# Decoder step with stick-breaking attention, window pooling, MLP and embedding gate

A Trainium2 kernel in raw Bass, and a series of changes to it. Each change is traced through the code, then its result is given.

The kernel streams 120 weight tiles from DRAM through the two slots of `raw`; the scalar queue rounds each tile into a `w_hi` slot and the vector queue puts the remainder into `w_lo`, both rings of four, so that three matmuls per product recover precision. Stage one runs four head pairs of eight tiles each: queries, keys, values, pooling input and four gate tiles, with stick-breaking attention for two heads interleaved between them. The GpSimd queue masks the score diagonals in `work` and computes window means in scratch space at the end of `gates`. Mixing, output projection, MLP and embedding stages follow. Counting semaphores order the queues against one another: `full` counts finished results, `taken` counts results read out of PSUM, and `whi_done` and `wlo_done` count split weight tiles.

## The inputs

The reference program's inputs, by name, type and shape:

~~~text
x_prompt: float32 [1, 512, 1024]
x_sample: float32 [1, 32, 1024]
cache_k: float32 [1, 1, 256, 8, 64]
cache_v: float32 [1, 1, 256, 8, 64]
state_pool: float32 [1, 1, 15, 512]
p_prompt: float32 [1, 1, 512, 256]
p_sample: float32 [1, 1, 32, 256]
g_mix: float32 [1, 1024]
w_in: float32 [1, 1024, 4096]
b_gate: float32 [1, 2048]
w_pool_grp: float32 [1, 4, 128, 128]
pool_scale: float32 [1, 512]
w_pool_up: float32 [1, 512, 1024]
w_sb_up: float32 [1, 512, 1024]
w_out: float32 [1, 1024, 1024]
g_mlp: float32 [1, 1024]
w_up: float32 [1, 1024, 4096]
w_down: float32 [1, 4096, 1024]
g_ple: float32 [1, 1024]
w_ple_gate: float32 [1, 1024, 1024]
w_ple_proj: float32 [1, 256, 1024]
g_final: float32 [1024]
~~~

## The kernel

This version passes the check below. Parts that the changes do not touch are left out, as marked.

~~~python
from contextlib import ExitStack
import numpy as np
import concourse.bass as bass
from concourse import mybir
ALU = mybir.AluOpType
ACT = mybir.ActivationFunctionType
F32 = mybir.dt.float32
F32R = mybir.dt.float32r
P = 128
D_MODEL = 1024
SEQ = 512
DEC = 32
PAST = 256
TOK = SEQ + DEC
HALF = TOK // 2
HEADS = 8
DH = 64
PAIRS = HEADS * DH // P
GROUPS = 4
WINDOWS = (2, 4, 8, 16)
STATE = max(WINDOWS) - 1
D_FF = 4 * D_MODEL
PLE = 256
EPS = 1e-6
KT = D_MODEL // P
QB = SEQ // P
S1_PER = 8
POOL_SQUARES = KT // 2
T_MIX = PAIRS * S1_PER
T_OUT = T_MIX + KT
T_MLP = T_OUT + KT
CHUNKS = D_FF // D_MODEL
MLP_PER = 2 * KT
T_PLE = T_MLP + CHUNKS * MLP_PER
N_TILES = T_PLE + KT
W_RING = 4
RAW_RING = 2
AHEAD = W_RING - 1
N_GRP = T_MIX
N_VS = N_GRP + GROUPS + KT // 2
N_POOL = [N_GRP + GROUPS + m + (m >= KT // 2) for m in range(KT)]
N_ATT = N_GRP + GROUPS + KT + 1
N_OUT = N_ATT + KT
N_STAT1 = N_OUT + KT + 1
N_MLP = N_STAT1
N_STAT2 = N_MLP + CHUNKS * MLP_PER + 1
N_PLE = N_STAT2
N_STAT3 = N_PLE + 2 * KT
def mlp_result(j):
    return N_MLP + j if j else N_STAT1 - 1
def gate_result(m):
    return N_PLE + 2 * m if m else N_STAT2 - 1
Z_OFF = (0, 512, 1024, 896)
Z_LEN = tuple(SEQ - P * b for b in range(QB))
Z_COLS = sum(Z_LEN)
ZS = HEADS * DEC
PADW = STATE + SEQ + STATE + DEC
U_PROMPT = STATE
U_STATE = STATE + SEQ
U_SAMPLE = U_STATE + STATE
LOG_EXP = "natural_log_exp_and_others"
SIGMOID = "sigmoid_and_others"
def result_slot(n):
    return n % 4 if n < 4 or n >= N_ATT else n % 2
def taken_by(n):
    return n + 2 if n in (N_STAT1 - 1, N_STAT2 - 1) else n if n in (N_STAT1, N_STAT2) else n + 1
def result_before(n):
    for m in range(n - 1, -1, -1):
        if result_slot(m) == result_slot(n):
            return m
    return None
def results_by(t):
    if t < 0:
        return None
    if t < T_MIX:
        return t + 1
    if t < T_MIX + KT // 2:
        return N_POOL[2 * (t - T_MIX) + 1] + 1
    if t < T_OUT:
        return N_ATT + 2 * (t - T_MIX - KT // 2) + 2
    if t < T_MLP:
        return N_OUT + (t - T_OUT) + 1
    if t < T_PLE:
        return mlp_result(t - T_MLP) + 1
    return gate_result(t - T_PLE) + 1
def hybrid_step_kernel(nc, w_tiles, x_t, p_t, ck_t, cv, state_t, w_grp, w_ple, vecs,
                       y_t, k_t, v_t, pool_t):
    ctx = ExitStack()
    with ctx:
        def sb(name, shape, dt=F32):
            return ctx.enter_context(nc.sbuf_tensor(name, shape, dt))
        def sem(name):
            return ctx.enter_context(nc.semaphore(name))
        raw = sb("raw", [P, RAW_RING, D_MODEL])
        w_hi = sb("w_hi", [P, W_RING, KT, P], F32R)
        w_lo = sb("w_lo", [P, W_RING, KT, P], F32R)
        a_hi = sb("a_hi", [P, KT * TOK], F32R)
        a_lo = sb("a_lo", [P, KT * TOK], F32R)
        b_hi = sb("b_hi", [P, KT * TOK], F32R)
# ... lines 100 to 104 left out
        upad = sb("upad", [P, GROUPS, PADW])
        ysb = sb("ysb", [P, PAIRS, TOK])
        work = sb("work", [P, Z_COLS])
        ckt = sb("ckt", [P, PAIRS, PAST])
        cvn = sb("cvn", [P, PAST // P, HEADS * DH])
        qbd = sb("qbd", [P, PAIRS, 2 * DEC])
        kst = sb("kst", [P, PAIRS, DEC])
# ... lines 112 to 118 left out
        psum = ctx.enter_context(nc.psum_tensor("psum", [P, 8, 512], F32))
# ... lines 120 to 122 left out
        def halves(ap):
            return ap.rearrange("p (a c) -> p a c", a=2)
        def cols(buf, k, lo=0, hi=TOK):
            return buf[:, k * TOK + lo:k * TOK + hi]
        def result(n):
            s = result_slot(n)
            return psum[:, 2 * s:2 * s + 2, 0:HALF]
        def pair_result(j, i):
            return result(j if isinstance(i, int) and i == 0 else S1_PER + j)
        flat = psum[:, 4:7, :].rearrange("p a c -> p (a c)")
        z_ps = flat[:, 0:Z_COLS]
# ... lines 134 to 137 left out
        QOF, KOF, VOF, SOF, GOF = 0, TOK, 2 * TOK, 2 * TOK + SEQ, KT * TOK - GROUPS * P
        MOF = SOF + Z_COLS
        assert MOF + TOK <= GOF
        gates_flat = gates[:, :, :].rearrange("p k t -> p (k t)")
        window = [gates_flat[:, 2 * KT * TOK - n * PADW:][:, 0:PADW] for n in (1, 2)]
        def mean_part(part, g):
            return mean0[part][:, :] if g == 0 else (b_hi, b_lo)[part][:, (QOF, KOF, MOF)[g - 1]:][:, 0:TOK]
        work_s = work[:, 0:2 * ZS]
        work_s2 = work[0:DEC, 2 * ZS:3 * ZS]
        vsn = work[0:DEC, 3 * ZS:3 * ZS + HEADS * DH]
        acc = work[:, 0:TOK]
        var = work[:, TOK:2 * TOK]
        p_raw = gates[:, 0:2, :]
        wp_raw = gates[:, 2:6, 0:SEQ]
        pr_of, wp_of = 0, 2 * TOK
        taken = sem("taken")
        x_in = [sem(f"x_in{k}") for k in range(KT)]
        vec_in = sem("vec_in")
        grp_in = sem("grp_in")
        past_in = sem("past_in")
        state_in = sem("state_in")
        ple_in = sem("ple_in")
        half_in = [sem("half_in0"), sem("half_in1")]
        half_hi_done = sem("half_hi_done")
        half_lo_done = sem("half_lo_done")
        raw_in = [sem(f"raw_in{s}") for s in range(RAW_RING)]
        whi_done = sem("whi_done")
        wlo_done = sem("wlo_done")
        full = sem("full")
        const_made = sem("const_made")
        base_made = sem("base_made")
        xhi_done = sem("xhi_done")
        xlo_done = sem("xlo_done")
        pool_own = sem("pool_own")
        sq_done = sem("sq_done")
        sq_added = sem("sq_added")
        stat0 = sem("stat0")
        var_done = sem("var_done")
# ... lines 176 to 183 left out
        vlo_done = sem("vlo_done")
        kv_out = [sem("k_out"), sem("v_out")]
        z_done = sem("z_done")
        ln_done = sem("ln_done")
# ... lines 188 to 196 left out
        o_done = sem("o_done")
        y_done = sem("y_done")
        mean_done = sem("mean_done")
        mhi_done = sem("mhi_done")
        mlo_done = sem("mlo_done")
        ghi_done = sem("ghi_done")
        glo_done = sem("glo_done")
        ybhi_done = sem("ybhi_done")
        yblo_done = sem("yblo_done")
        sig_done = sem("sig_done")
# ... lines 207 to 215 left out
        psig_done = sem("psig_done")
        fin_done = sem("fin_done")
        out_done = sem("out_done")
        pool_out = sem("pool_out")
        block = ctx.enter_context(nc.Block())
        N_CONST = STATE + 1 + 5
        @block.sync
        def _(sp):
            first = (("w", 0), ("x", 0), ("x", 1), ("w", 1), ("x", 2), ("x", 3), ("x", 4), ("w", 2), ("x", 5),
                     ("x", 6), ("x", 7))
            for what, n in first:
                if what == "x":
                    sp.dma_start(xt[:, n, :], x_t[n, :, :]).then_inc(x_in[n], 16)
                elif n < 2:
                    part = slice(n * D_MODEL // 2, (n + 1) * D_MODEL // 2)
                    sp.dma_start(raw[:, 0, part], w_tiles[0, :, part]).then_inc(half_in[n], 16)
                else:
                    sp.dma_start(raw[:, 1, :], w_tiles[1, :, :]).then_inc(raw_in[1], 16)
            with sp.Fori(1, N_TILES // RAW_RING) as r:
                for s in range(RAW_RING):
                    sp.wait_ge(wlo_done, r * RAW_RING + (s - RAW_RING + 1))
                    sp.dma_start(raw[:, s, :], w_tiles[r * RAW_RING + s, :, :]).then_inc(raw_in[s], 16)
            for k in range(KT):
                sp.wait_ge(fin_done, k + 1)
                sp.dma_start(y_t[k, :, :], xt[:, k, :]).then_inc(out_done, 16)
            sp.wait_ge(out_done, 16 * KT)
        @block.gpsimd
        def _(pool):
            pool.memset(ident[:, :], 0.0).then_inc(base_made, 1)
            pool.memset(work[:, 0:P], -1.0).then_inc(base_made, 1)
            pool.memset(work[:, P:2 * P], -1.0).then_inc(base_made, 1)
# ... lines 247 to 257 left out
            def link(ins):
                pool_own_count[0] += 1
                ins.then_inc(pool_own, 1)
                pool.wait_ge(pool_own, pool_own_count[0])
# ... lines 262 to 271 left out
            def window_sums(g):
                pool.wait_ge(taken, 4 + g * S1_PER)
                if g == 0:
                    pool.wait_ge(state_in, 16)
                u = upad[:, g, :]
                pool.dma_start(pool_t[0, :, g, :], u[:, U_STATE - STATE:U_STATE]).then_inc(pool_out, 16)
                pool.dma_start(pool_t[1, :, g, :], u[:, PADW - STATE:PADW]).then_inc(pool_out, 16)
                src, lo, reach = u, 0, 1
                for level in range(WINDOWS[g].bit_length() - 1):
                    dst = window[level % 2]
                    link(pool.tensor_tensor(dst[:, lo + reach:PADW], src[:, lo + reach:PADW],
                                            src[:, lo:PADW - reach], ALU.add))
                    src, lo, reach = dst, lo + reach, 2 * reach
                return src
            def window_mean(g, src):
                w, u = WINDOWS[g], upad[:, g, :]
                early = src[:, U_PROMPT:U_PROMPT + w]
                full_sum, mean = src[:, U_PROMPT + w:PADW], src[:, U_PROMPT:PADW]
                pool.tensor_scalar(full_sum, full_sum, 1.0 / w, None, ALU.mult)
                link(pool.tensor_tensor(early, early, invc[:, 0:w], ALU.mult))
                pool.wait_ge(pool_out, 32 * (g + 1))
                pool.tensor_tensor(u[:, U_PROMPT:PADW], mean, u[:, U_PROMPT:PADW], ALU.subtract)\
                    .then_inc(mean_done, 1)
            def mask_diagonals(done):
                for b in range(QB):
                    d = work[:, Z_OFF[b]:Z_OFF[b] + P]
                    pool.affine_select(out=d, in_=d, compare_op=ALU.is_gt, fill=0.0,
                                       base=0, pattern=[[1, P]], channel_multiplier=-1).then_inc(done, 1)
            for g in range(HEADS):
                pool.wait_ge(sp_done, g + 1)
                mask_diagonals(spm_done)
                if g % 2 == 0:
                    sums = window_sums(g // 2)
                if g == HEADS - 2:
                    window_mean(g // 2, sums)
                pool.wait_ge(prob_done, g + 1)
                mask_diagonals(pm_done)
                if g % 2 == 0 and g != HEADS - 2:
                    window_mean(g // 2, sums)
            new = work_s2.rearrange("p (h q) -> p h q", h=HEADS)
            for ready, done in ((sp_done, spm_done), (prob_done, pm_done)):
                pool.wait_ge(ready, HEADS + 1)
                pool.affine_select(out=new, in_=new, compare_op=ALU.is_gt, fill=0.0,
                                   base=0, pattern=[[0, HEADS], [1, DEC]], channel_multiplier=-1).then_inc(done, 1)
        @block.scalar
        def _(act):
            act.dma_start(vec[:, :], vecs).then_inc(vec_in, 16)
            def split(t, i=0, per=0, left=None):
                if left is None:
                    left = results_by(t - W_RING)
                s = t % W_RING
                act.wait_ge(raw_in[t % RAW_RING], 16 * (t // RAW_RING + t % RAW_RING) + i * (16 * per // RAW_RING))
                if left is not None:
                    act.wait_ge(full, left + i * per)
                act.activation(w_hi[:, s, :, :].rearrange("p k c -> p (k c)"), raw[:, t % RAW_RING, :],
                               ACT.Copy).then_inc(whi_done, 1)
            def input_hi(k, g):
                act.activation(cols(a_hi, k), xt[:, k, :], ACT.Copy, scale=g[:, k:k + 1]).then_inc(xhi_done, 1)
            def square(k, n0):
                if k >= 2:
                    act.wait_ge(sq_added, n0 + k - 1)
                act.activation(ev[:, 1 + k % 2, 0:TOK], xt[:, k, :], ACT.Square).then_inc(sq_done, 1)
            def root(nth):
                act.activation(ev[:, 1, 0:TOK], var, ACT.Ln).then_inc(log_done, 1)
                act.wait_ge(log_done, nth)
                act.activation(ev[:, 1, 0:TOK], ev[:, 1, 0:TOK], ACT.Exp, scale=-0.5).then_inc(root_done, 1)
            def tables(name):
                act.preload_act_table_set(name)
            def half(n, done):
                part = slice(n * D_MODEL // 2, (n + 1) * D_MODEL // 2)
                act.wait_ge(half_in[n], 16)
                act.activation(w_hi[:, 0, :, :].rearrange("p k c -> p (k c)")[:, part], raw[:, 0, part],
                               ACT.Copy).then_inc(done, 1)
            tables(LOG_EXP)
            half(0, half_hi_done)
            act.wait_ge(vec_in, 16)
            for k in range(KT):
                act.wait_ge(x_in[k], 16)
                input_hi(k, g_mix)
                if k == 1:
                    half(1, whi_done)
                if k == 4:
                    split(1)
            act.dma_start(ev[:, 0, 0:GROUPS * P], w_grp).then_inc(grp_in, 16)
            act.dma_start(upad[:, :, U_STATE:U_SAMPLE], state_t).then_inc(state_in, 16)
            for k in range(POOL_SQUARES, KT):
# ... lines 358 to 360 left out
            act.wait_ge(grp_in, 16)
            act.activation(b_hi[:, GOF:GOF + GROUPS * P], ev[:, 0, 0:GROUPS * P], ACT.Copy).then_inc(ghi_done, 1)
            split(3)
            act.wait_ge(var_done, 1)
            root(1)
            def chain(hh, i):
                g = 2 * i + hh
                act.wait_ge(z_done, g + 1)
                act.activation(work[:, :], z_ps, ACT.Abs).then_inc(act_own, 1)
                act.wait_ge(act_own, 2 * g + 1)
                act.activation(work[:, :], work[:, :], ACT.Exp, scale=-1.0).then_inc(act_own, 1)
                act.wait_ge(act_own, 2 * g + 2)
                act.activation(work[:, :], work[:, :], ACT.Ln, bias=1.0).then_inc(ln_done, 1)
            def stick_hi(hh, i):
                g = 2 * i + hh
                act.wait_ge(spm_done, g * QB + QB)
                act.activation(b_hi[:, SOF:SOF + Z_COLS], work[:, :], ACT.Copy).then_inc(shi_done, 1)
            def prob(hh, i):
                g = 2 * i + hh
                act.wait_ge(c_done, g + 1)
                act.activation(work[:, :], z_ps, ACT.Exp).then_inc(prob_done, 1)
            def prob_hi(hh, i):
                g = 2 * i + hh
                act.wait_ge(pm_done, g * QB + QB)
                act.activation(b_hi[:, SOF:SOF + Z_COLS], work[:, :], ACT.Copy).then_inc(phi_done, 1)
            def mean_hi(g):
                act.wait_ge(mean_done, g + 1)
                out = mean_part(0, g)
                act.activation(out[:, 0:SEQ], upad[:, g, U_PROMPT:U_STATE], ACT.Copy)
                act.activation(out[:, SEQ:TOK], upad[:, g, U_SAMPLE:PADW], ACT.Copy).then_inc(mhi_done, 1)
            def sigmoid(m):
                act.activation(gates[:, m, :], gates[:, m, :], ACT.Sigmoid,
                               bias=bgate[:, m:m + 1]).then_inc(sig_done, 1)
            def pair(i):
                first = isinstance(i, int) and i == 0
                last = isinstance(i, int) and i == PAIRS - 1
                if not first:
                    split(AHEAD + 0, i, S1_PER, 0)
                act.wait_ge(taken, 1 + i * S1_PER)
                act.activation(b_hi[:, QOF:QOF + TOK], ev[:, 0, 0:TOK], ACT.Copy).then_inc(qkhi_done, 1)
                split(AHEAD + 1, i, S1_PER, 1)
                act.wait_ge(taken, 2 + i * S1_PER)
                act.activation(b_hi[:, KOF:KOF + TOK], ev[:, 1, 0:TOK], ACT.Copy).then_inc(qkhi_done, 1)
                act.dma_start(k_t[i, :, :], ev[:, 1, 0:TOK]).then_inc(kv_out[0], 16)
                if not first:
                    prob(1, i - 1)
                split(AHEAD + 2, i, S1_PER, 2)
                if not first:
                    prob_hi(1, i - 1)
                chain(0, i)
                split(AHEAD + 3, i, S1_PER, 3)
                stick_hi(0, i)
                act.wait_ge(taken, 3 + i * S1_PER)
                act.dma_start(v_t[i, :, :], ev[:, 2, 0:TOK]).then_inc(kv_out[1], 16)
                act.wait_ge(vt_done, i + 1)
                act.activation(b_hi[:, VOF:VOF + SEQ], o_ps, ACT.Copy).then_inc(vhi_done, 1)
                split(AHEAD + 4, i, S1_PER, 4)
                if last:
                    tables(SIGMOID)
                    for m in range(KT):
                        sigmoid(m)
                    tables(LOG_EXP)
                    mean_hi(0)
                split(AHEAD + 5, i, S1_PER, 5)
# ... lines 425 to 437 left out
            act.dma_start(cvn[:, :, :], cv).then_inc(past_in, 16)
            with act.Fori(1, PAIRS - 1) as i:
                pair(i)
            pair(PAIRS - 1)
            def group_hi(g):
                act.wait_ge(full, N_GRP + g + 1)
                act.activation(halves(cols(a_hi, PAIRS + g)), result(N_GRP + g), ACT.Copy,
                               scale=pscale[:, g:g + 1]).then_inc(ghi_done, 1)
            for g in range(GROUPS):
                group_hi(g)
            split(T_MIX + AHEAD)
            split(T_MIX + 1 + AHEAD)
            prob(1, PAIRS - 1)
            prob_hi(1, PAIRS - 1)
            split(T_MIX + 2 + AHEAD)
            act.wait_ge(y_done, HEADS)
            av = a_hi[:, 0:PAIRS * TOK].rearrange("p (k t) -> p k t", k=PAIRS)
            act.activation(av[:, :, 0:SEQ], ysb[:, :, 0:SEQ], ACT.Copy).then_inc(ybhi_done, 1)
            act.wait_ge(z_done, HEADS + 1)
            act.wait_ge(plo_done, HEADS)
            act.activation(work_s, zs_ps, ACT.Abs).then_inc(act_own, 1)
            act.activation(work_s2, zs2_ps, ACT.Abs).then_inc(act_own, 1)
            act.wait_ge(act_own, 2 * HEADS + 2)
            act.activation(work_s, work_s, ACT.Exp, scale=-1.0).then_inc(act_own, 1)
            act.activation(work_s2, work_s2, ACT.Exp, scale=-1.0).then_inc(act_own, 1)
            act.wait_ge(act_own, 2 * HEADS + 4)
            act.activation(work_s, work_s, ACT.Ln, bias=1.0).then_inc(act_own, 1)
            act.activation(work_s2, work_s2, ACT.Ln, bias=1.0).then_inc(ln_done, 1)
            split(T_MIX + 3 + AHEAD)
            act.wait_ge(c_done, HEADS + 1)
            act.activation(work_s, zs_ps, ACT.Exp).then_inc(act_own, 1)
            act.activation(work_s2, zs2_ps, ACT.Exp).then_inc(prob_done, 1)
            tables(SIGMOID)
            act.wait_ge(y_done, HEADS + 2)
            act.activation(av[:, :, SEQ:TOK], ysb[:, :, SEQ:TOK], ACT.Copy).then_inc(ybhi_done, 1)
            act.wait_ge(taken, T_MIX)
            for m in range(KT):
                sigmoid(KT + m)
            for m in range(KT):
                if m % 2 == 0:
                    split(T_MIX + KT // 2 + m // 2 + AHEAD)
                act.wait_ge(mix_done, m + 1)
                act.activation(cols(b_hi, m), gates[:, m, :], ACT.Copy).then_inc(bhi_done, 1)
            tables(LOG_EXP)
            act.wait_ge(blo_done, KT)
            act.dma_start(p_raw, p_t).then_inc(ple_in, 16)
            act.dma_start(wp_raw, w_ple).then_inc(ple_in, 16)
            for m in range(KT):
                split(T_OUT + m + AHEAD)
                act.wait_ge(taken, N_OUT + m + 1)
                input_hi(m, g_mlp)
                square(m, KT)
            def mlp(c, j, last=False):
                split(T_MLP + j + AHEAD, c, MLP_PER, mlp_result(j - 1) + 1 if j else None)
                if isinstance(c, int) and c == 0 and j == 0:
                    act.wait_ge(taken, taken_by(N_STAT1))
                    root(2)
                if j % MLP_PER < KT:
                    k = j % MLP_PER
                    act.wait_ge(h_done, c * KT + (j // MLP_PER * KT + k + 1))
                    act.activation(cols(b_hi, k), work[:, (k % 2) * TOK:(k % 2 + 1) * TOK],
                                   ACT.Copy).then_inc(hhi_done, 1)
                elif last:
                    m = j - KT
# ... lines 502 to 511 left out
            act.activation(b_hi[:, pr_of:pr_of + 2 * TOK].rearrange("p (k t) -> p k t", k=2), p_raw,
                           ACT.Copy).then_inc(pt_done, 1)
            act.activation(b_hi[:, wp_of:wp_of + 4 * SEQ].rearrange("p (k t) -> p k t", k=4), wp_raw,
                           ACT.Copy).then_inc(pt_done, 1)
            act.wait_ge(taken, taken_by(N_STAT2))
            root(3)
            tables(SIGMOID)
            for m in range(KT):
                if T_PLE + m + AHEAD < N_TILES:
# ... lines 521 to 523 left out
                if m == KT - 1:
                    tables(LOG_EXP)
                act.wait_ge(res_done, m + 1)
                square(m, 3 * KT)
            act.wait_ge(taken, taken_by(N_STAT3))
            root(4)
            act.wait_ge(pool_out, 32)
            for s in kv_out:
                act.wait_ge(s, 16 * PAIRS)
        @block.tensor
        def _(pe):
            def product(out, hi, lo, rhi, rlo, first, last, check=True):
                pe.matmul(out, hi, rhi, start=first, stop=False, skip_group_check=True)
                pe.matmul(out, hi, rlo, start=False, stop=False, skip_group_check=True)
                return pe.matmul(out, lo, rhi, start=False, stop=last, skip_group_check=True)
            def take(n, i=0, per=0):
                before = result_before(n) if isinstance(i, int) and i == 0 else n - 2
                if before is not None:
                    pe.wait_ge(taken, taken_by(before) + i * per)
            def dense(base, s, ks, acts, ready=None, weights_ready=None):
                for q, (k, wk) in enumerate(ks):
                    if ready is not None:
                        pe.wait_ge(*ready(k))
                    if weights_ready is not None and k % (KT // 2) == 0:
                        pe.wait_ge(*weights_ready(k))
                    hi, lo = acts
# ... lines 550 to 560 left out
            def weights(t, i=0, per=0):
                pe.wait_ge(wlo_done, t + 1 + i * per)
            ALL = [(k, k) for k in range(KT)]
            A = (a_hi, a_lo)
            B = (b_hi, b_lo)
            def tile(j, i):
                weights(j, i, S1_PER)
                take(j, i, S1_PER)
                dense(pair_result(j, i), j % W_RING, ALL, A).then_inc(full, 1)
            def stats(n):
                out = psum[:, 6:8, 0:HALF] if n is None else result(n)
                for h in range(2):
                    mm = pe.matmul(out[:, h, :], negone[:, :].bitcast(F32), acc[:, h * HALF:(h + 1) * HALF],
                                   start=True, stop=True)
                return mm
            def scores(hh, i):
                r = slice(DH * hh, DH * hh + DH)
                if hh == 0:
                    pe.wait_ge(qklo_done, 2 * i + 2)
                for b in range(QB):
                    z = z_ps[:, Z_OFF[b]:Z_OFF[b] + Z_LEN[b]]
                    keys = slice(KOF + P * b, KOF + P * (b + 1))
                    qs = slice(QOF + P * b, QOF + SEQ)
                    mm = product(z, b_hi[r, keys], b_lo[r, keys], b_hi[r, qs], b_lo[r, qs], b != 3, b != 1)
                mm.then_inc(z_done, 1)
            def sums(hh, i):
                g = 2 * i + hh
                pe.wait_ge(slo_done, g + 1)
                for b in range(QB):
                    for c in range(b, QB):
                        lhs = negtri if c == b else negone
                        z = z_ps[:, Z_OFF[b] + P * (c - b):Z_OFF[b] + Z_LEN[b]]
                        for part in (b_hi, b_lo):
                            mm = pe.matmul(z, lhs[:, :], part[:, SOF + Z_OFF[c]:SOF + Z_OFF[c] + Z_LEN[c]],
                                           start=False, stop=(c == QB - 1), skip_group_check=True)
                mm.then_inc(c_done, 1)
            def outputs(hh, i):
# ... lines 598 to 601 left out
                else:
                    pe.wait_ge(y_done, g)
                for b in range(QB):
                    vs = slice(VOF + P * b, VOF + P * (b + 1))
# ... lines 606 to 609 left out
            def v_rows(i):
                pe.wait_ge(taken, 3 + i * S1_PER)
                if not (isinstance(i, int) and i == 0):
                    pe.wait_ge(y_done, 2 * i)
                for b in range(QB):
                    mm = pe.transpose(o_ps[:, P * b:P * (b + 1)], ev[:, 2, P * b:P * (b + 1)], ident[:, :])
                mm.then_inc(vt_done, 1)
# ... lines 617 to 628 left out
            def pool_part(m):
                t, n = T_MIX + m // 2, N_POOL[m]
                weights(t)
                take(n)
                dense(result(n), t % W_RING, [(PAIRS + k, m % 2 * 4 + k) for k in range(4)], A,
                      (lambda k: (taken, N_GRP + 1 + k - PAIRS)) if m == 0 else None).then_inc(full, 1)
            def pair(i):
                first = isinstance(i, int) and i == 0
# ... lines 637 to 642 left out
                if first:
                    pe.wait_ge(const_made, N_CONST)
                    pe.wait_ge(sq_added, KT)
                    stats(None).then_inc(stat0, 1)
                else:
                    sums(1, i - 1)
# ... lines 649 to 693 left out
            pool_part(5)
            pe.wait_ge(spm_done, HEADS * QB + 1)
            tri, one = negtri[:, :].bitcast(F32), negone[:, :].bitcast(F32)
            for b in range(2):
# ... lines 698 to 704 left out
            pool_part(6)
            pe.wait_ge(pm_done, HEADS * QB + 1)
            pe.wait_ge(taken, N_VS + 1)
            for p in range(PAIRS):
# ... lines 709 to 724 left out
            for m in range(KT):
# ... lines 726 to 728 left out
                dense(result(n), t % W_RING, ALL, B,
                      (lambda k: (blo_done, k + 1)) if m == 0 else None).then_inc(full, 1)
            def mlp(c, j):
                t, n, up = T_MLP + j, mlp_result(j), j % MLP_PER < KT
# ... lines 733 to 752 left out
            for m in range(KT):
# ... lines 754 to 756 left out
                dense(result(n), t % W_RING, ALL, A,
                      (lambda k: (xlo_done, 2 * KT + k + 1)) if m == 0 else None).then_inc(full, 1)
                if m == 0:
                    take(N_STAT2)
# ... lines 761 to 776 left out
        def _(dve):
            own = [0]
            def link(ins):
                own[0] += 1
                ins.then_inc(dve_own, 1)
                dve.wait_ge(dve_own, own[0])
            def split(t, i=0, per=0):
                s = t % W_RING
                dve.wait_ge(whi_done, t + 1 + i * per)
                dve.tensor_tensor(w_lo[:, s, :, :].rearrange("p k c -> p (k c)"), raw[:, t % RAW_RING, :],
                                  w_hi[:, s, :, :].rearrange("p k c -> p (k c)"), ALU.subtract).then_inc(wlo_done, 1)
            def input_lo(k, g, n0):
                dve.wait_ge(xhi_done, n0 + k + 1)
                dve.scalar_tensor_tensor(out=cols(a_lo, k), in0=xt[:, k, :], scalar=g[:, k:k + 1],
                                         in1=cols(a_hi, k), op0=ALU.mult, op1=ALU.subtract).then_inc(xlo_done, 1)
            def add_square(k, n0):
                dve.wait_ge(sq_done, n0 - POOL_SQUARES + k + 1)
                e = ev[:, 1 + k % 2, 0:TOK]
                if k == 0:
                    dve.tensor_copy(acc, e).then_inc(sq_added, 1)
                else:
                    dve.wait_ge(sq_added, n0 + k)
                    dve.tensor_tensor(acc, acc, e, ALU.add).then_inc(sq_added, 1)
            def embeddings_lo():
                dve.wait_ge(pt_done, 2)
                dve.tensor_tensor(b_lo[:, pr_of:pr_of + 2 * TOK].rearrange("p (k t) -> p k t", k=2), p_raw,
                                  b_hi[:, pr_of:pr_of + 2 * TOK].rearrange("p (k t) -> p k t", k=2),
                                  ALU.subtract).then_inc(ptlo_done, 1)
                dve.tensor_tensor(b_lo[:, wp_of:wp_of + 4 * SEQ].rearrange("p (k t) -> p k t", k=4), wp_raw,
                                  b_hi[:, wp_of:wp_of + 4 * SEQ].rearrange("p (k t) -> p k t", k=4),
                                  ALU.subtract).then_inc(ptlo_done, 1)
            def inverse_rms(sums, nth, signal):
                dve.tensor_scalar(halves(var), sums, -1.0 / D_MODEL, EPS, ALU.mult, ALU.add).then_inc(signal, 1)
                dve.wait_ge(root_done, nth)
                r, t = ev[:, 1, 0:TOK], ev[:, 2, 0:TOK]
                link(dve.scalar_tensor_tensor(out=t, in0=r, scalar=-0.5, in1=r, op0=ALU.mult, op1=ALU.mult))
                link(dve.tensor_tensor(t, t, var, ALU.mult))
                link(dve.scalar_tensor_tensor(out=rn[:, :], in0=t, scalar=1.5, in1=r, op0=ALU.add, op1=ALU.mult))
            def normed(n, out, i=0, per=0, banks=None):
                dve.wait_ge(full, n + 1 + i * per)
                return dve.tensor_tensor(halves(out), result(n) if banks is None else banks, halves(rn[:, :]), ALU.mult)
            def half(n, hi_done, done):
                part = slice(n * D_MODEL // 2, (n + 1) * D_MODEL // 2)
                dve.wait_ge(hi_done, 1)
                dve.tensor_tensor(w_lo[:, 0, :, :].rearrange("p k c -> p (k c)")[:, part], raw[:, 0, part],
                                  w_hi[:, 0, :, :].rearrange("p k c -> p (k c)")[:, part],
                                  ALU.subtract).then_inc(done, 1)
            half(0, half_hi_done, half_lo_done)
# ... lines 825 to 841 left out
            def stick(hh, i):
                g = 2 * i + hh
                dve.wait_ge(ln_done, g + 1)
                dve.scalar_tensor_tensor(out=work[:, :], in0=z_ps, scalar=0.0, in1=work[:, :],
                                         op0=ALU.max, op1=ALU.add).then_inc(sp_done, 1)
            def stick_lo(hh, i):
                dve.wait_ge(shi_done, 2 * i + hh + 1)
                dve.tensor_tensor(b_lo[:, SOF:SOF + Z_COLS], work[:, :], b_hi[:, SOF:SOF + Z_COLS],
                                  ALU.subtract).then_inc(slo_done, 1)
            def prob_lo(hh, i):
                dve.wait_ge(phi_done, 2 * i + hh + 1)
                dve.tensor_tensor(b_lo[:, SOF:SOF + Z_COLS], work[:, :], b_hi[:, SOF:SOF + Z_COLS],
                                  ALU.subtract).then_inc(plo_done, 1)
            def head_out(hh, i):
                r = slice(DH * hh, DH * hh + DH)
                dve.wait_ge(o_done, 2 * i + hh + 1)
                dve.tensor_copy(ysb[r, i, 0:SEQ], o_ps[r, :]).then_inc(y_done, 1)
            def gate(jj, i):
                j = 4 + jj
                dve.wait_ge(full, j + 1 + i * S1_PER)
                dve.tensor_tensor(halves(gates[:, 4 * i + jj, :]), pair_result(j, i), halves(rn[:, :]), ALU.mult)\
                   .then_inc(taken, 1)
            def mean_lo(g):
                dve.wait_ge(mhi_done, g + 1)
                hi, lo = mean_part(0, g), mean_part(1, g)
                dve.tensor_tensor(lo[:, 0:SEQ], upad[:, g, U_PROMPT:U_STATE], hi[:, 0:SEQ], ALU.subtract)
                dve.tensor_tensor(lo[:, SEQ:TOK], upad[:, g, U_SAMPLE:PADW], hi[:, SEQ:TOK], ALU.subtract)\
                   .then_inc(mlo_done, 1)
            def group_lo(g):
                dve.wait_ge(ghi_done, g + 2)
                dve.scalar_tensor_tensor(out=halves(cols(a_lo, PAIRS + g)), in0=result(N_GRP + g),
                                         scalar=pscale[:, g:g + 1], in1=halves(cols(a_hi, PAIRS + g)),
                                         op0=ALU.mult, op1=ALU.subtract).then_inc(taken, 1)
            def pair(i):
                first = isinstance(i, int) and i == 0
                last = isinstance(i, int) and i == PAIRS - 1
                q, k, v = (ev[:, n, 0:TOK] for n in range(3))
                if not first:
                    split(AHEAD + 0, i, S1_PER)
                dve.wait_ge(full, 1 + i * S1_PER)
# ... lines 882 to 884 left out
                for h in range(2):
                    r = slice(DH * h, DH * (h + 1))
                    dve.tensor_copy(qbd[r, i, DEC * h:DEC * (h + 1)], q[r, SEQ:TOK])
                dve.wait_ge(qkhi_done, 2 * i + 1)
                dve.tensor_tensor(b_lo[:, QOF:QOF + TOK], q, b_hi[:, QOF:QOF + TOK], ALU.subtract)\
                   .then_inc(qklo_done, 1)
                split(AHEAD + 1, i, S1_PER)
                if not first:
                    dve.wait_ge(kv_out[0], 16 * i)
                normed(1, k, i, S1_PER, pair_result(1, i)).then_inc(taken, 1)
                dve.wait_ge(taken, 2 + i * S1_PER)
                dve.tensor_copy(kst[:, i, :], k[:, SEQ:TOK])
                dve.wait_ge(qkhi_done, 2 * i + 2)
                dve.tensor_tensor(b_lo[:, KOF:KOF + TOK], k, b_hi[:, KOF:KOF + TOK], ALU.subtract)\
                   .then_inc(qklo_done, 1)
                split(AHEAD + 2, i, S1_PER)
                if not first:
                    prob_lo(1, i - 1)
                if not first:
                    dve.wait_ge(kv_out[1], 16 * i)
                normed(2, v, i, S1_PER, pair_result(2, i)).then_inc(taken, 1)
                dve.wait_ge(taken, 3 + i * S1_PER)
                dve.tensor_copy(vst[:, i, :], v[:, SEQ:TOK])
                if not first:
                    head_out(1, i - 1)
                    stick(0, i)
                    split(AHEAD + 3, i, S1_PER)
                dve.wait_ge(full, 4 + i * S1_PER)
                u = upad[:, i, :]
                dve.tensor_tensor(u[:, U_PROMPT:U_PROMPT + HALF], pair_result(3, i)[:, 0, :], rn[:, 0:HALF], ALU.mult)
                dve.tensor_tensor(u[:, U_PROMPT + HALF:U_STATE], pair_result(3, i)[:, 1, 0:SEQ - HALF],
                                  rn[:, HALF:SEQ], ALU.mult)
                dve.tensor_tensor(u[:, U_SAMPLE:PADW], pair_result(3, i)[:, 1, SEQ - HALF:HALF],
                                  rn[:, SEQ:TOK], ALU.mult).then_inc(taken, 1)
                if first:
                    stick(0, i)
                    split(AHEAD + 3)
                stick_lo(0, i)
                dve.wait_ge(vhi_done, i + 1)
                dve.tensor_tensor(b_lo[:, VOF:VOF + SEQ], o_ps, b_hi[:, VOF:VOF + SEQ], ALU.subtract)\
                   .then_inc(vlo_done, 1)
                split(AHEAD + 4, i, S1_PER)
                gate(0, i)
                split(AHEAD + 5, i, S1_PER)
                if last:
                    dve.wait_ge(mean_done, GROUPS)
                gate(1, i)
                split(AHEAD + 6, i, S1_PER)
                if last:
                    mean_lo(0)
                prob_lo(0, i)
                gate(2, i)
                head_out(0, i)
                split(AHEAD + 7, i, S1_PER)
                stick(1, i)
                if last:
                    mean_lo(1)
                stick_lo(1, i)
                gate(3, i)
                if last:
                    mean_lo(2)
                    mean_lo(3)
                    for s in kv_out:
                        dve.wait_ge(s, 16 * PAIRS)
            pair(0)
            with dve.Fori(1, PAIRS - 1) as i:
                pair(i)
            pair(PAIRS - 1)
            ah = a_hi[:, 0:PAIRS * TOK].rearrange("p (k t) -> p k t", k=PAIRS)
            al = a_lo[:, 0:PAIRS * TOK].rearrange("p (k t) -> p k t", k=PAIRS)
            def heads_lo(nth, c):
                dve.wait_ge(ybhi_done, nth)
                dve.tensor_tensor(al[:, :, c], ysb[:, :, c], ah[:, :, c], ALU.subtract).then_inc(yblo_done, 1)
            def gated(n, g, nth):
                dve.wait_ge(sig_done, nth)
                dve.wait_ge(full, n + 1)
                dve.tensor_tensor(halves(gates[:, g, :]), result(n), halves(gates[:, g, :]), ALU.mult)\
                   .then_inc(taken, 1)
# ... lines 963 to 975 left out
            dve.tensor_copy(vsn, psum[0:DEC, 2 * result_slot(N_VS), :]).then_inc(taken, 1)
            dve.wait_ge(ln_done, HEADS + 1)
            dve.scalar_tensor_tensor(out=work_s, in0=zs_ps, scalar=0.0, in1=work_s, op0=ALU.max, op1=ALU.add)
            dve.scalar_tensor_tensor(out=work_s2, in0=zs2_ps, scalar=0.0, in1=work_s2,
# ... lines 980 to 982 left out
            split(T_MIX + 3 + AHEAD)
            dve.wait_ge(o_done, HEADS + 1)
            for h in range(2):
                r = slice(DH * h, DH * (h + 1))
                o = os_ps.rearrange("p (k q) -> p k q", k=PAIRS)
                dve.tensor_copy(ysb[r, :, SEQ:TOK], o[r, :, DEC * h:DEC * (h + 1)]).then_inc(y_done, 1)
            heads_lo(2, slice(SEQ, TOK))
            gated(N_POOL[6], 6, 7)
# ... lines 991 to 1001 left out
            def add_residual(n, m, i=0, per=0):
                dve.wait_ge(full, n + 1 + i * per)
                dve.tensor_tensor(halves(xt[:, m, :]), result(n), halves(xt[:, m, :]), ALU.add).then_inc(taken, 1)
# ... lines 1005 to 1009 left out
            def mlp(c, j, last=False):
                split(T_MLP + j + AHEAD, c, MLP_PER)
                n = mlp_result(j)
                if isinstance(c, int) and c == 0 and j == 0:
                    dve.wait_ge(full, N_STAT1 + 1)
                    inverse_rms(result(N_STAT1), 2, taken)
# ... lines 1016 to 1058 left out
_SHAPES = [("y_t", (KT, P, TOK)), ("k_t", (PAIRS, P, TOK)), ("v_t", (PAIRS, P, TOK)),
           ("pool_t", (2, P, GROUPS, STATE))]
def kernel(x_prompt, x_sample, cache_k, cache_v, state_pool, p_prompt, p_sample,
# ... lines 1062 to 1065 left out
    def rows(a):
        return np.ascontiguousarray(a)
    def column_tiles(w, starts):
        return [w[:, c:c + P].reshape(KT, P, P).transpose(1, 0, 2).reshape(P, KT * P) for c in starts]
    def features_first(prompt, sample):
        return np.concatenate([prompt, sample], axis=0).T
    def per_partition(v):
        return v.reshape(-1, P).T
# ... lines 1074 to 1078 left out
    W = HEADS * DH
# ... lines 1080 to 1105 left out
    ins = [nc.dram_tensor(n, a.shape, F32, kind="ExternalInput").ap() for n, a in arrays.items()]
    outs = [nc.dram_tensor(n, s, F32, kind="ExternalOutput").ap() for n, s in _SHAPES]
# ... lines 1108 to 1117 left out
~~~

## The check

Each version is built for the chip and then run in the instruction-level simulator with its race detector on. The run must end, and the outputs must be finite and agree with the reference within bounds. A version can fail by a data race (a PSUM bank conflict among them), a semaphore race, a deadlock, NaN or inf, wrong values, a read of memory that it has not written, or a refusal by the build. The simulator fills memory that was never written with NaN and refuses most reads of bytes that still belong to an earlier tile.

## Change 1, to the kernel above

~~~diff
--- before.py
+++ after.py
@@ -321,7 +321,7 @@
                     left = results_by(t - W_RING)
                 s = t % W_RING
                 act.wait_ge(raw_in[t % RAW_RING], 16 * (t // RAW_RING + t % RAW_RING) + i * (16 * per // RAW_RING))
-                if left is not None:
+                if left:
                     act.wait_ge(full, left + i * per)
                 act.activation(w_hi[:, s, :, :].rearrange("p k c -> p (k c)"), raw[:, t % RAW_RING, :],
                                ACT.Copy).then_inc(whi_done, 1)
~~~

The guard around the `full` wait in the scalar queue's `split` changes from `left is not None` to `left`, so a `left` of 0 now issues no wait. Two things are to be checked: whether the last tile of pair `i - 1` has been read from its `w_hi` slot before `split(AHEAD + 0, i, S1_PER, 0)` overwrites it, and whether every other `split` call keeps the `full` wait it needs.

`split(AHEAD + 0, i, S1_PER, 0)` handles weight tile 8i + 3 and writes `w_hi` slot 3. That slot last held tile 8i − 1, which `tile(7, i - 1)` reads through `j % W_RING` = 3; the end of its matmuls raises `full` to 8i. With `left` 0 and `per` 8, `act.wait_ge(full, left + i * per)` asks for exactly 8i. Zero is false in `if left:`, so that wait is no longer issued.

The call still waits for `raw_in[1]` at 32 + 64i. That covers the landing in `raw`, and the load behind it waited for `wlo_done` at 8i + 2, a count of vector subtractions and not of matmuls. The engines run in parallel, so the `ACT.Copy` can replace slot 3 while `tile(7, i - 1)` still reads it.

The other printed calls pass 1 to 5, or take `results_by`, which gives `None` or at least 1; `mlp` passes positive counts or `None`. Those keep their waits. From pair 1 on, the write to `w_hi` races with the tensor queue's read.

Verdict: it fails with a data race.

Result: the version failed with a data race.

~~~text
RaceCondition: Single-core race (core 0)
WRITE(w_hi) without proper synchronization with prior op READ(w_hi) which is PE instruction #402, but this WRITE is only synchronized with PE instructions through #398.
Prior Instruction I-1479 :  PE Matmult out=[dt.float32@psum_set+1536:[[4096, 128], [1, 272]]] in=[dt.float32r@a_lo_set+272:[[4352, 128], [1, 272]], dt.float32r@w_hi_set+3072:[[4096, 128], [1, 128]]] start_tensor_calc=False stop_tensor_calc=False tile_size=(128, 128) tile_position=(0, 0) 
Current Instruction I-398 : ACT Activation wait:S[raw_in1]>=R[Activation_tmp_395] out=[dt.float32r@w_hi_set+3072:[[4096, 128], [1, 1024]]] in=[dt.float32@raw_set+1024:[[2048, 128], [1, 1024]], 0, 1, 0] func=ActivationFunctionType.Copy  update:S[whi_done]++1
~~~

## Change 2, to the kernel above

~~~diff
--- before.py
+++ after.py
@@ -897,8 +897,8 @@
                 dve.wait_ge(qkhi_done, 2 * i + 2)
                 dve.tensor_tensor(b_lo[:, KOF:KOF + TOK], k, b_hi[:, KOF:KOF + TOK], ALU.subtract)\
                    .then_inc(qklo_done, 1)
-                split(AHEAD + 2, i, S1_PER)
                 if not first:
+                    split(AHEAD + 2, i, S1_PER)
                     prob_lo(1, i - 1)
                 if not first:
                     dve.wait_ge(kv_out[1], 16 * i)
@@ -917,6 +917,8 @@
                 dve.tensor_tensor(u[:, U_SAMPLE:PADW], pair_result(3, i)[:, 1, SEQ - HALF:HALF],
                                   rn[:, SEQ:TOK], ALU.mult).then_inc(taken, 1)
                 if first:
+                    split(AHEAD + 1)
+                    split(AHEAD + 2)
                     stick(0, i)
                     split(AHEAD + 3)
                 stick_lo(0, i)
@@ -932,6 +934,7 @@
                 split(AHEAD + 6, i, S1_PER)
                 if last:
                     mean_lo(0)
+                    mean_lo(1)
                 prob_lo(0, i)
                 gate(2, i)
                 head_out(0, i)
~~~

On the vector queue, the first pair's `split(AHEAD + 2)` moves behind the `upad` writes, joined by a `split(AHEAD + 1)` call, and the last pair gains a `mean_lo(1)` before `prob_lo(0, i)`. Two things are to be checked: whether `wlo_done` counts each finished `w_lo` tile exactly once, and whether `mean_lo(1)` finds its input ready and its `b_lo` columns free wherever it is called.

Each vector `split` ends in `.then_inc(wlo_done, 1)`, and its readers count one per tile: `weights` waits for `t + 1 + i * per`, and the sync queue loads tile `r * RAW_RING + s` once `wlo_done` reaches `r * RAW_RING + (s - RAW_RING + 1)`. In the first pair `split(AHEAD + 1, i, S1_PER)` keeps its place and handles tile 4; the new `split(AHEAD + 1)` behind the `upad` writes handles tile 4 again.

By that count the first call is increment 5. Tile 6 (r = 3, s = 0) waits for exactly 5, so its DMA into `raw[:, 0, :]` may start then. The second call waits only for `whi_done` at 5, already met by the copy of tile 4, and reads `raw[:, 0, :]` while tile 6 is being written there. No wait orders the two.

In the last pair `mean_lo(1)` is now called twice. The vector queue is FIFO and the first pair comes earlier, so the data race on `raw` is met first.

Verdict: it fails with a data race.

Result: the version failed with a data race.

~~~text
RaceCondition: Single-core race (core 0)
READ(raw) without proper synchronization with prior op WRITE(raw) that updates raw_in0 to 48, but this READ only waited on raw_in0 >= 32. The prior op is SDMA packets on HWDGE queue of SP (qSPDynamicHW) engines 0,1,2,3,4,5,6,7,8,9,10,11,12,13,14,15 (#15 on engine 0).
Prior Instruction I-77 :  SP DMACopy out=[dt.float32@raw_set:[[2048, 128], [1, 1024]], R64[SP_bcreg0_lo:SP_bcreg0_hi]] in=[dt.float32@w_tiles_set:R[SP_tmp_75][[1024, 128], [1, 1024]], R64[SP_bcreg0_lo:SP_bcreg0_hi]] queue=qSPDynamicHW mode=Copy oob_is_err=True cce_op=AluOpType.bypass single_packet=False ant_dge_precooked=True  update:S[raw_in0]+=16
[cut]
~~~

## Change 3, to the kernel above

~~~diff
--- before.py
+++ after.py
@@ -157,7 +157,7 @@
         past_in = sem("past_in")
         state_in = sem("state_in")
         ple_in = sem("ple_in")
-        half_in = [sem("half_in0"), sem("half_in1")]
+        half_in = sem("half_in")
         half_hi_done = sem("half_hi_done")
         half_lo_done = sem("half_lo_done")
         raw_in = [sem(f"raw_in{s}") for s in range(RAW_RING)]
@@ -228,7 +228,7 @@
                     sp.dma_start(xt[:, n, :], x_t[n, :, :]).then_inc(x_in[n], 16)
                 elif n < 2:
                     part = slice(n * D_MODEL // 2, (n + 1) * D_MODEL // 2)
-                    sp.dma_start(raw[:, 0, part], w_tiles[0, :, part]).then_inc(half_in[n], 16)
+                    sp.dma_start(raw[:, 0, part], w_tiles[0, :, part]).then_inc(half_in, 16)
                 else:
                     sp.dma_start(raw[:, 1, :], w_tiles[1, :, :]).then_inc(raw_in[1], 16)
             with sp.Fori(1, N_TILES // RAW_RING) as r:
@@ -321,7 +321,7 @@
                     left = results_by(t - W_RING)
                 s = t % W_RING
                 act.wait_ge(raw_in[t % RAW_RING], 16 * (t // RAW_RING + t % RAW_RING) + i * (16 * per // RAW_RING))
-                if left is not None:
+                if left:
                     act.wait_ge(full, left + i * per)
                 act.activation(w_hi[:, s, :, :].rearrange("p k c -> p (k c)"), raw[:, t % RAW_RING, :],
                                ACT.Copy).then_inc(whi_done, 1)
@@ -339,7 +339,7 @@
                 act.preload_act_table_set(name)
             def half(n, done):
                 part = slice(n * D_MODEL // 2, (n + 1) * D_MODEL // 2)
-                act.wait_ge(half_in[n], 16)
+                act.wait_ge(half_in, 16 * (n + 1))
                 act.activation(w_hi[:, 0, :, :].rearrange("p k c -> p (k c)")[:, part], raw[:, 0, part],
                                ACT.Copy).then_inc(done, 1)
             tables(LOG_EXP)
~~~

The two half-tile loads into `raw[:, 0, :]` now share one semaphore `half_in`, awaited at 16 and 32, and `split` waits on `full` only for a nonzero `left`. Two things are to be checked: whether `half_in` at 16 implies that the first half has landed wholly, and whether the `w_hi` slot written by `split(AHEAD + 0, i, S1_PER, 0)` has been read by its earlier matmuls.

The sync queue issues the load of half 0, two `x` loads and the load of half 1 with no wait between them, and both halves now raise `half_in` by 16. `half(0, half_hi_done)` waits for 16. The Trainium skill's page "DMA: Bandwidth & Descriptors" states that a DMA's 16 consists of single increments from engines that finish independently, and that two DMAs in flight on one semaphore can fill each other's count. Twelve engines done with half 0 plus four of them done with half 1 also make 16, and the `ACT.Copy` then reads parts of `raw[:, 0, part]` that have not landed. Only the wait for 32 is unambiguous.

In `split(AHEAD + 0, i, S1_PER, 0)` a `left` of 0 is false, so the wait for `full` at 8i is not issued, and `w_hi` slot 3 can be overwritten while `tile(7, i - 1)` reads it. This second fault arises from pair 1 on. `half(0, half_hi_done)` follows the first `tables(LOG_EXP)` near the head of the scalar queue, so the semaphore race on `half_in` is met first.

Verdict: it fails with a semaphore race.

Result: the version failed with a semaphore race.

~~~text
SemaphoreRace: Activation (I-294) waits for semaphore $114 half_in >= 16, which can be met by SP (I-52) (incremented it to 16) and also by SP (I-55) (incremented it to 32): on hardware the wait may pass after either.
~~~
